# Post-norm residual update shared between the Vector engine and GpSimd, with fused scale-and-gate products staged for three of the eight chunks

A Trainium2 kernel in raw Bass, reviewed for correctness before it was run.

## The reference

~~~python
import functools
import jax, jax.numpy as jnp
from jax import lax
import numpy as np
D_MODEL = 1024
BATCH = 1
SEQ = 128
DEPTH = 2
DEC_BATCH = 1
DEC_SEQ = 512
PAST_LEN = 128
GRID_W = 64
HEAD_DIM = 64
Q_BLOCK = 128
EPS = 1e-6
ROPE_THETA = 10000.0
MIX_WIDTH = D_MODEL
N_EVEN = (DEPTH + 1) // 2
N_ODD = DEPTH // 2
POOL_WINDOWS = (2, 4, 8, 16)
POOL_GROUPS = len(POOL_WINDOWS)
POOL_WIDTH = MIX_WIDTH // 4
POOL_GW = POOL_WIDTH // POOL_GROUPS
B_HEADS = (MIX_WIDTH - POOL_WIDTH) // HEAD_DIM
B_KV = B_HEADS // 3
EVEN_SIZES = (POOL_WIDTH, B_HEADS * HEAD_DIM, B_KV * HEAD_DIM, B_KV * HEAD_DIM)
C_HEADS = MIX_WIDTH // 2 // HEAD_DIM
C_KV = C_HEADS // 4
C_WINDOW = 128
D_HEADS = MIX_WIDTH // 2 // HEAD_DIM
NA_ROWS = 8
NA_COLS = 16
ODD_SIZES = (C_HEADS * HEAD_DIM, C_KV * HEAD_DIM, C_KV * HEAD_DIM,
             D_HEADS * HEAD_DIM, D_HEADS * HEAD_DIM, D_HEADS * HEAD_DIM)
D_FF = 2816
CONV_W = 3
kernel_name = 'hybrid_diffusion_prefix_trunk_step'
def split_cols(u, sizes):
    offs, acc = [], 0
    for s in sizes[:-1]:
        acc += s
        offs.append(acc)
    return jnp.split(u, offs, axis=-1)
def rmsnorm(x, g):
    x32 = x.astype(jnp.float32)
    y = x32 * lax.rsqrt(jnp.mean(x32 * x32, axis=-1, keepdims=True) + EPS)
    return (y * g.astype(jnp.float32)).astype(x.dtype)
def modulation(cvec, w_mod, b_mod):
    m = jax.nn.silu(cvec) @ w_mod + b_mod
    return tuple(t[:, None, :] for t in jnp.split(m, 6, axis=-1))
def axial_rope(n_tokens):
    t = jnp.arange(n_tokens)
    row = (t // GRID_W).astype(jnp.float32)
    col = (t % GRID_W).astype(jnp.float32)
    axis_dim = HEAD_DIM // 2
    inv_freq = ROPE_THETA ** (-jnp.arange(0, axis_dim, 2, dtype=jnp.float32) / axis_dim)
    ang = jnp.concatenate([row[:, None] * inv_freq, col[:, None] * inv_freq], axis=-1)
    return jnp.cos(ang)[None, :, None, :], jnp.sin(ang)[None, :, None, :]
def apply_rope(x, cos, sin):
    x32 = x.astype(jnp.float32)
    x1, x2 = x32[..., 0::2], x32[..., 1::2]
    out = jnp.stack([x1 * cos - x2 * sin, x1 * sin + x2 * cos], axis=-1).reshape(x.shape)
    return out.astype(x.dtype)
def softmax_logits(s, sink):
    if sink is None:
        return jax.nn.softmax(s, axis=-1)
    m = jnp.maximum(jnp.max(s, axis=-1, keepdims=True), sink)
    e = jnp.exp(s - m)
    return e / (jnp.sum(e, axis=-1, keepdims=True) + jnp.exp(sink - m))
def attend_blocked(q, k, v, sink=None):
    Bn, Sq, H, dh = q.shape
    KV = k.shape[2]
    G = H // KV
    scale = dh ** -0.5
    qb = jnp.moveaxis(q.reshape(Bn, Sq // Q_BLOCK, Q_BLOCK, KV, G, dh), 1, 0)
    sink_b = None if sink is None else sink.astype(jnp.float32).reshape(KV, G)[None, :, :, None, None]
    def one_block(qblk):
        s = jnp.einsum('bqkgd,bskd->bkgqs', qblk, k, preferred_element_type=jnp.float32) * scale
        p = softmax_logits(s, sink_b).astype(v.dtype)
        return jnp.einsum('bkgqs,bskd->bqkgd', p, v)
    o = lax.map(one_block, qb)
    return jnp.moveaxis(o, 0, 1).reshape(Bn, Sq, H, dh)
def window_attention(q, k, v, ctx_k, ctx_v, sink):
    Bn, N, H, dh = q.shape
    KV = k.shape[2]
    G = H // KV
    nb = N // Q_BLOCK
    scale = dh ** -0.5
    def band(x):
        xb = jnp.pad(x.reshape(Bn, nb, Q_BLOCK, KV, dh), ((0, 0), (1, 1), (0, 0), (0, 0), (0, 0)))
        return jnp.concatenate([xb[:, :-2], xb[:, 1:-1], xb[:, 2:]], axis=2)
    kb, vb = band(k), band(v)
    qb = q.reshape(Bn, nb, Q_BLOCK, KV, G, dh)
    q_pos = jnp.arange(N).reshape(nb, Q_BLOCK)
    k_pos = (jnp.arange(nb)[:, None] - 1) * Q_BLOCK + jnp.arange(3 * Q_BLOCK)[None, :]
    valid = ((jnp.abs(q_pos[:, :, None] - k_pos[:, None, :]) <= C_WINDOW)
             & (k_pos >= 0)[:, None, :] & (k_pos < N)[:, None, :])
    s_loc = jnp.einsum('bnqkgd,bnskd->bnkgqs', qb, kb, preferred_element_type=jnp.float32) * scale
    s_loc = jnp.where(valid[None, :, None, None], s_loc, -jnp.inf)
    s_ctx = jnp.einsum('bnqkgd,bskd->bnkgqs', qb, ctx_k, preferred_element_type=jnp.float32) * scale
    sink_b = sink.astype(jnp.float32).reshape(KV, G)[None, None, :, :, None, None]
    p = softmax_logits(jnp.concatenate([s_loc, s_ctx], axis=-1), sink_b).astype(v.dtype)
    n_loc = 3 * Q_BLOCK
    o = (jnp.einsum('bnkgqs,bnskd->bnqkgd', p[..., :n_loc], vb)
         + jnp.einsum('bnkgqs,bskd->bnqkgd', p[..., n_loc:], ctx_v))
    return o.reshape(Bn, N, H, dh)
def neighbourhood_attention(q, k, v, ctx_k, ctx_v, rpb):
    Bn, N, H, dh = q.shape
    rows = N // GRID_W
    kh = min(NA_ROWS, rows)
    kw = NA_COLS
    scale = dh ** -0.5
    qg = q.reshape(Bn, rows, GRID_W, H, dh)
    kg = k.reshape(Bn, rows, GRID_W, H, dh)
    vg = v.reshape(Bn, rows, GRID_W, H, dh)
    col = jnp.arange(GRID_W)
    col_start = jnp.clip(col - kw // 2, 0, GRID_W - kw)
    col_idx = col_start[:, None] + jnp.arange(kw)[None, :]
    ix = (col_idx - col[:, None] + NA_COLS - 1)[:, None, :]
    n_loc = kh * kw
    def one_row(r):
        row_start = jnp.clip(r - kh // 2, 0, rows - kh)
        iy = (row_start + jnp.arange(kh) - r + NA_ROWS - 1)[None, :, None]
        bias = rpb[:, iy, ix].reshape(H, GRID_W, n_loc)
        def gather(x):
            xr = lax.dynamic_slice_in_dim(x, row_start, kh, axis=1)
            xn = xr[:, :, col_idx]
            return jnp.swapaxes(xn, 1, 2).reshape(Bn, GRID_W, n_loc, H, dh)
        kn, vn = gather(kg), gather(vg)
        qr = lax.dynamic_index_in_dim(qg, r, axis=1, keepdims=False)
        s_loc = jnp.einsum('bwhd,bwnhd->bhwn', qr, kn, preferred_element_type=jnp.float32) * scale + bias
        s_ctx = jnp.einsum('bwhd,bshd->bhws', qr, ctx_k, preferred_element_type=jnp.float32) * scale
        p = jax.nn.softmax(jnp.concatenate([s_loc, s_ctx], axis=-1), axis=-1).astype(v.dtype)
        return (jnp.einsum('bhwn,bwnhd->bwhd', p[..., :n_loc], vn)
                + jnp.einsum('bhws,bshd->bwhd', p[..., n_loc:], ctx_v))
    out = lax.map(one_row, jnp.arange(rows))
    return jnp.moveaxis(out, 0, 1).reshape(Bn, N, H, dh)
def pool_mixer(a, w_pool, pool_scale):
    Bn, N, _ = a.shape
    a32 = a.reshape(Bn, N, POOL_GROUPS, POOL_GW).astype(jnp.float32)
    csum = jnp.pad(jnp.cumsum(a32, axis=1), ((0, 0), (1, 0), (0, 0), (0, 0)))
    t = jnp.arange(N)[:, None]
    w = jnp.array(POOL_WINDOWS)[None, :]
    lo = jnp.clip(t - w // 2, 0, N)
    hi = jnp.clip(t - w // 2 + w, 0, N)
    grp = jnp.arange(POOL_GROUPS)[None, :]
    win_sum = csum[:, hi, grp] - csum[:, lo, grp]
    mean = win_sum / (hi - lo).astype(jnp.float32)[None, :, :, None]
    pooled = (mean - a32).astype(a.dtype)
    y = jnp.einsum('bngc,gcd->bngd', pooled, w_pool)
    return y.reshape(Bn, N, POOL_WIDTH) * pool_scale
def even_mixer(h, w_in, w_out, w_pool, pool_scale, g_q, g_k, rope=None, ctx=None):
    Bn, N, _ = h.shape
    a, q, k, v = split_cols(h @ w_in, EVEN_SIZES)
    q = rmsnorm(q.reshape(Bn, N, B_HEADS, HEAD_DIM), g_q)
    k = rmsnorm(k.reshape(Bn, N, B_KV, HEAD_DIM), g_k)
    v = v.reshape(Bn, N, B_KV, HEAD_DIM)
    ya = pool_mixer(a, w_pool, pool_scale)
    if ctx is None:
        yb = attend_blocked(q, k, v)
    else:
        cos, sin = rope
        ctx_k, ctx_v = ctx
        yb = attend_blocked(apply_rope(q, cos, sin),
                            jnp.concatenate([apply_rope(k, cos, sin), ctx_k], axis=1),
                            jnp.concatenate([v, ctx_v], axis=1))
    y = jnp.concatenate([ya, yb.reshape(Bn, N, -1)], axis=-1) @ w_out
    return y, (k, v)
def odd_mixer(h, w_in, w_out, sink, rpb, rope=None, ctx=None):
    Bn, N, _ = h.shape
    qc, kc, vc, qd, kd, vd = split_cols(h @ w_in, ODD_SIZES)
    qc = qc.reshape(Bn, N, C_HEADS, HEAD_DIM)
    kc = kc.reshape(Bn, N, C_KV, HEAD_DIM)
    vc = vc.reshape(Bn, N, C_KV, HEAD_DIM)
    qd = qd.reshape(Bn, N, D_HEADS, HEAD_DIM)
    kd = kd.reshape(Bn, N, D_HEADS, HEAD_DIM)
    vd = vd.reshape(Bn, N, D_HEADS, HEAD_DIM)
    if ctx is None:
        yc = attend_blocked(qc, kc, vc, sink)
        yd = attend_blocked(qd, kd, vd)
    else:
        cos, sin = rope
        ck_c, cv_c, ck_d, cv_d = ctx
        yc = window_attention(apply_rope(qc, cos, sin), apply_rope(kc, cos, sin), vc, ck_c, cv_c, sink)
        yd = neighbourhood_attention(qd, kd, vd, ck_d, cv_d, rpb)
    y = jnp.concatenate([yc.reshape(Bn, N, -1), yd.reshape(Bn, N, -1)], axis=-1) @ w_out
    return y, (kc, vc, kd, vd)
def conv_ffn(h, w_in, w_conv, w_out):
    N = h.shape[1]
    u = h @ w_in
    pad = CONV_W // 2
    up = jnp.pad(u, ((0, 0), (pad, pad), (0, 0)))
    u = sum(up[:, j:j + N] * w_conv[j] for j in range(CONV_W))
    gate, val = jnp.split(u, 2, axis=-1)
    return (jax.nn.silu(gate) * val) @ w_out
def trunk_layer(x, mod, g_mix_pre, g_mix_post, g_ffn_pre, g_ffn_post, w_ffn_in, w_ffn_conv, w_ffn_out, mixer):
    shift1, scale1, gate1, shift2, scale2, gate2 = mod
    h = rmsnorm(x, g_mix_pre) * (1 + scale1) + shift1
    y, ctx_state = mixer(h)
    x = x + gate1 * rmsnorm(y, g_mix_post)
    h = rmsnorm(x, g_ffn_pre) * (1 + scale2) + shift2
    x = x + gate2 * rmsnorm(conv_ffn(h, w_ffn_in, w_ffn_conv, w_ffn_out), g_ffn_post)
    return x, ctx_state
def setup_inputs(seed: int = 0) -> dict:
    key = jax.random.key(seed)
    ks = jax.random.split(key, 28)
    def nrm(k, shape, scale=1.0):
        return jax.random.normal(k, shape, jnp.float32) * scale
    even_in = sum(EVEN_SIZES)
    odd_in = sum(ODD_SIZES)
    return {
        'x_prompt': nrm(ks[0], (BATCH, SEQ, D_MODEL)),
        'x_sample': nrm(ks[1], (DEC_BATCH, DEC_SEQ, D_MODEL)),
        'cache_b_k': nrm(ks[2], (DEC_BATCH, N_EVEN, PAST_LEN, B_KV, HEAD_DIM)),
        'cache_b_v': nrm(ks[3], (DEC_BATCH, N_EVEN, PAST_LEN, B_KV, HEAD_DIM)),
        'cache_c_k': nrm(ks[4], (DEC_BATCH, N_ODD, PAST_LEN, C_KV, HEAD_DIM)),
        'cache_c_v': nrm(ks[5], (DEC_BATCH, N_ODD, PAST_LEN, C_KV, HEAD_DIM)),
        'cache_d_k': nrm(ks[6], (DEC_BATCH, N_ODD, PAST_LEN, D_HEADS, HEAD_DIM)),
        'cache_d_v': nrm(ks[7], (DEC_BATCH, N_ODD, PAST_LEN, D_HEADS, HEAD_DIM)),
        'c': nrm(ks[8], (DEC_BATCH, D_MODEL)),
        'c_ctx': nrm(ks[9], (D_MODEL,)),
        'w_mod': nrm(ks[10], (DEPTH, D_MODEL, 6 * D_MODEL), 0.5 * D_MODEL ** -0.5),
        'b_mod': nrm(ks[11], (DEPTH, 6 * D_MODEL), 0.01),
        'g_mix_pre': 1.0 + nrm(ks[12], (DEPTH, D_MODEL), 0.05),
        'g_mix_post': 1.0 + nrm(ks[13], (DEPTH, D_MODEL), 0.05),
        'g_ffn_pre': 1.0 + nrm(ks[14], (DEPTH, D_MODEL), 0.05),
        'g_ffn_post': 1.0 + nrm(ks[15], (DEPTH, D_MODEL), 0.05),
        'w_in_even': nrm(ks[16], (N_EVEN, D_MODEL, even_in), D_MODEL ** -0.5),
        'w_pool': nrm(ks[17], (N_EVEN, POOL_GROUPS, POOL_GW, POOL_GW), POOL_GW ** -0.5),
        'pool_scale': 1.0 + nrm(ks[18], (N_EVEN, POOL_WIDTH), 0.1),
        'g_q_b': 1.0 + nrm(ks[19], (N_EVEN, HEAD_DIM), 0.05),
        'g_k_b': 1.0 + nrm(ks[20], (N_EVEN, HEAD_DIM), 0.05),
        'w_in_odd': nrm(ks[21], (N_ODD, D_MODEL, odd_in), D_MODEL ** -0.5),
        'sink_c': nrm(ks[22], (N_ODD, C_HEADS)),
        'rpb_d': nrm(ks[23], (N_ODD, D_HEADS, 2 * NA_ROWS - 1, 2 * NA_COLS - 1), 0.2),
        'w_mix_out': nrm(ks[24], (DEPTH, MIX_WIDTH, D_MODEL), MIX_WIDTH ** -0.5),
        'w_ffn_in': nrm(ks[25], (DEPTH, D_MODEL, 2 * D_FF), D_MODEL ** -0.5),
        'w_ffn_conv': nrm(ks[26], (DEPTH, CONV_W, 2 * D_FF), CONV_W ** -0.5),
        'w_ffn_out': nrm(ks[27], (DEPTH, D_FF, D_MODEL), D_FF ** -0.5),
    }
def reference(x_prompt, x_sample, cache_b_k, cache_b_v, cache_c_k, cache_c_v, cache_d_k, cache_d_v,
              c, c_ctx, w_mod, b_mod, g_mix_pre, g_mix_post, g_ffn_pre, g_ffn_post,
              w_in_even, w_pool, pool_scale, g_q_b, g_k_b, w_in_odd, sink_c, rpb_d,
              w_mix_out, w_ffn_in, w_ffn_conv, w_ffn_out):
    cos, sin = axial_rope(x_sample.shape[1])
    xp, xs = x_prompt, x_sample
    b_k, b_v, c_k, c_v, d_k, d_v = [], [], [], [], [], []
    for l in range(DEPTH):
        i = l // 2
        ffn = (g_mix_pre[l], g_mix_post[l], g_ffn_pre[l], g_ffn_post[l], w_ffn_in[l], w_ffn_conv[l], w_ffn_out[l])
        mod_p = modulation(c_ctx[None, :], w_mod[l], b_mod[l])
        mod_s = modulation(c, w_mod[l], b_mod[l])
        if l % 2 == 0:
            mix = functools.partial(even_mixer, w_in=w_in_even[i], w_out=w_mix_out[l], w_pool=w_pool[i],
                                    pool_scale=pool_scale[i], g_q=g_q_b[i], g_k=g_k_b[i])
            xp, (kb, vb) = trunk_layer(xp, mod_p, *ffn, mixer=mix)
            xs, _ = trunk_layer(xs, mod_s, *ffn, mixer=functools.partial(
                mix, rope=(cos, sin), ctx=(cache_b_k[:, i], cache_b_v[:, i])))
            b_k.append(kb)
            b_v.append(vb)
        else:
            mix = functools.partial(odd_mixer, w_in=w_in_odd[i], w_out=w_mix_out[l], sink=sink_c[i], rpb=rpb_d[i])
            xp, (kc, vc, kd, vd) = trunk_layer(xp, mod_p, *ffn, mixer=mix)
            xs, _ = trunk_layer(xs, mod_s, *ffn, mixer=functools.partial(
                mix, rope=(cos, sin),
                ctx=(cache_c_k[:, i], cache_c_v[:, i], cache_d_k[:, i], cache_d_v[:, i])))
            c_k.append(kc)
            c_v.append(vc)
            d_k.append(kd)
            d_v.append(vd)
    new_b_k = jnp.stack(b_k, axis=1)
    new_b_v = jnp.stack(b_v, axis=1)
    new_c_k = jnp.stack(c_k, axis=1)
    new_c_v = jnp.stack(c_v, axis=1)
    new_d_k = jnp.stack(d_k, axis=1)
    new_d_v = jnp.stack(d_v, axis=1)
    return (xp, xs, new_b_k, new_b_v, new_c_k, new_c_v, new_d_k, new_d_v)
_drawn_inputs = setup_inputs
def setup_inputs(seed=0):
    import zlib
    import numpy as np
    out = dict(_drawn_inputs(seed))
    spreads = {}
    factors = {'cache_b_k': 4.464,
     'cache_b_v': 3.277,
     'g_mix_post': 2.762,
     'g_ffn_post': 2.929,
     'g_q_b': 8.0,
     'sink_c': 8.0,
     'rpb_d': 3.929}
    for name, (base, spread) in spreads.items():
        noise = np.random.default_rng([zlib.crc32(name.encode()), seed]).standard_normal(out[name].shape)
        drawn = base * np.exp(spread * noise) if base else spread * noise
        out[name] = __import__('jax').numpy.asarray(drawn.astype(out[name].dtype))
    for name, factor in factors.items():
        out[name] = (out[name] * factor).astype(out[name].dtype)
    return out
~~~

## The kernel before

This version passed the check below.

Parts that the change does not touch are left out, as marked.

~~~python
from contextlib import ExitStack
import concourse.bass as bass
from concourse import mybir
from concourse.alu_op_type import AluOpType as ALU
F32 = mybir.dt.float32
F32R = mybir.dt.float32r
ACT = mybir.ActivationFunctionType
AX = mybir.AxisListType
P = 128
D = 1024
KD = D // P
NS = 512
NP = 128
NT = NS + NP
HT = NT // 2
DH = 64
SCALE = DH ** -0.5
BIG = 3e38
EPS = 1e-6
FH = 11
PAD = 8
AW = PAD + NS + 2 * PAD + NP + PAD
AP0 = PAD + NS + 2 * PAD
UW = 1 + NS + 2 + NP + 1
UP0 = 1 + NS + 2
CW = UW - 2
CP0 = UP0 - 1
SLOT = FH * P
CTX0, PR0 = NS, NS + NP
POOL_STEPS = 18
RPB = 15 * 64
UNITS = {}
NU = 0
# ... lines 34 to 37 left out
PHASES = list(UNITS)
ADDED = ((0, "fout1"), (1, "mix"), (1, "fout1"))
JOBS = 10
PAIRS = ([("B", it, i) for it in range(3) for i in range(2)],
         [(kind, it, i) for kind in "CD" for it in range(2) for i in range(2)])
class Job:
    def __init__(self, kind, it, pair, t, half, index, latent, staged):
# ... lines 45 to 57 left out
        self.kslot = 2 if kind == "C" else pair
        self.chunk = 2 * it + pair + {"B": 2, "C": 0, "D": 4}[kind]
        self.head = 2 * it + pair + 4 * half if kind == "C" else 4 * it + 2 * pair + half
        self.v_col = {"B": P * pair + DH * half, "C": DH * half, "D": P + DH * self.head}[kind]
# ... lines 62 to 75 left out
UNITS_OF = attention_units()
def kchunks(phase):
    return FH if phase[1].startswith("fout") else KD
def program(nc, a, o):
    with ExitStack() as ctx:
# ... lines 81 to 90 left out
        def sem(name):
            return ctx.enter_context(nc.semaphore(name))
# ... lines 93 to 122 left out
        gains = sb("gains", [P, 2, 4, KD])
        coef = sb("coef", [P, 2, 2, 4, KD])
        small = sb("small", [P, 2 + 2 + 8])
        pscale = small[:, 0:2]
        gqk = small[:, 2:4]
        sink = small[:, 4:12]
        stat8 = sb("stat8", [P, 3, 4])
        sums = sb("sums", [P, 70, 2])
        sinks = sb("sinks", [P, 20, 2])
        std = sb("std", [P, 8])
        assert place[0] <= 229368, place[0]
        pos = [region_h]
        def over(name, shape, dt=F32):
            n = 4
            for s in shape[1:]:
                n *= s
            t = at(name, shape, dt, pos[0])
            pos[0] += n
            return t
        qh = over("qh", [P, 2, NT], F32R)
        ql = over("ql", [P, 2, NT], F32R)
        kh = over("kh", [P, 3, 6 * P], F32R)
        kl = over("kl", [P, 3, 6 * P], F32R)
        pb3 = over("pb3", [P, 3, NT])
        pb = [pb3[:, 0, :], pb3[:, 1, :], pb3[:, 2, :], pb4[:, :]]
        assert pos[0] <= region_f
        pos[0] = region_h
        mh = over("mh", [P, 2, 1024], F32R)
        ml = over("ml", [P, 2, 1024], F32R)
        pos[0] = region_f
        qk = over("qk", [P, 13, 6 * P])
        v1 = over("v1", [P, 6, NT])
        assert pos[0] <= region_f + 2 * FH * NT * 4
        pos[0] = region_f + 4 * 8448
        v0 = over("v0", [P, 6, 2 * P])
        cwide0 = over("cwide0", [P, 2, 1024])
        ring0 = [over(f"ring0_{b}", [P, 1024])[:, :] for b in range(2)]
        assert pos[0] <= region_f + 2 * FH * NT * 4
        cwide1 = at("cwide1", [P, 2, 1024], F32, region_c)
        product1 = at("product1", [P, 1024], F32, region_c + 8192)[:, :]
        yf = y[:, :, :].rearrange("p k n -> p (k n)")
        def ring(base, n, width, where=work):
            return [where[:, base + i * width:base + (i + 1) * width] for i in range(n)]
        sq = ring(0, 2, NT)
        tn = ring(1280, 2, NT)
        hf = ring(2560, 2, NT)
        acc = tn[0]
        ub = ring(0, 2, UW)
        cb = ring(2 * UW, 2, CW)
        sg = work[:, 2 * UW + 2 * CW:2 * UW + 3 * CW]
        fft = work[:, 2 * UW + 3 * CW:2 * UW + 3 * CW + NT]
        mraw = [work[:, i * 1024:(i + 1) * 1024] for i in range(4)]
        apad = ring(0, 2, AW)
        ptmp = ring(2 * AW, 2, AW)
        icnt = ring(4 * AW, 2, NT)
        erow = ring(0, 4, RPB)
        pts = work[:, 3968:5248].rearrange("p (s n) -> p s n", s=2)
        product0 = work[:, 4096:5120]
        ring1 = [work[:, 2572:2572 + 1024], work[:, 3968:3968 + 1024]]
        mrow = [yf[0:4, i * 512:(i + 1) * 512] for i in range(2)]
        qkf = qk[:, :, :].rearrange("p k n -> p (k n)")
        sq_first = ring(6144, 2, NT, qkf)
        rope_temps = [(ring(6144, 2, NS, qkf), ring(7168, 2, NS, qkf)), (ring(0, 2, NS, yf), ring(1024, 2, NS, yf))]
        hst = spare[:, 16:96].rearrange("p (t n) -> p t n", n=16)
        ps = ctx.enter_context(nc.psum_tensor("ps", [P, 8, 512], F32))
        psf = ps[:, :, :].rearrange("p b n -> p (b n)")
        bankA = [ps[:, 0, 0:HT], ps[:, 2, 0:HT]]
        bankB = [ps[:, 1, 0:HT], ps[:, 3, 0:HT]]
        latent = [ps[:, 0, :], ps[:, 2, :]]
        context = [ps[:, 1, 0:NP], ps[:, 3, 0:NP]]
        turned = [ps[:, 4, :], ps[:, 6, :]]
        turned_ctx = [ps[:, 5, 0:NP], ps[:, 7, 0:NP]]
        statA, statB = ps[:, 5, 0:HT], ps[:, 6, 0:HT]
        token_sums = psf[:, 3072:3072 + NT].rearrange("p (t n) -> p t n", n=P)
        inverse_rows = psf[:, 2048:2048 + NT]
        key_inverse = [psf[:, 3072:3072 + NT], psf[:, 2048:2048 + NT]]
        s_raw = [sem("weights_loaded_0"), sem("weights_loaded_1")]
        s_hi = sem("weights_hi")
        s_lo = sem("weights_lo")
        s_unit = sem("unit_multiplied")
        s_fa = sem("first_half_read")
        s_fb = sem("second_half_read")
        s_const = sem("constants_loaded")
        s_ctx = sem("cached_context_loaded")
        s_ctx1 = sem("cached_context_1_loaded")
        s_cvec = sem("c_loaded")
        s_xk = [sem(f"x_loaded_{k}") for k in range(KD)]
        s_azero = sem("pool_pads_zeroed")
        s_uzero = sem("conv_pads_zeroed")
        s_csilu = sem("c_activated")
# ... lines 213 to 230 left out
        s_row = sem("reciprocal_row_spread")
        s_t = sem("normed_ready")
        s_tu = sem("normed_used")
        s_hh = sem("h_hi")
        s_hl = sem("h_lo")
# ... lines 236 to 282 left out
        CONSTS = [("cos", cos[:, :]), ("sin", sin[:, :]), ("maskd", maskd[:, :]),
# ... lines 284 to 287 left out
        n_const = len(CONSTS)
        def chunk(t, k):
            return t[:, bass.ds(k, 1), :].rearrange("p a n -> p (a n)")
        def part(t, k, f, n):
            return t[:, bass.ds(k, 1), f:f + n].rearrange("p a n -> p (a n)")
        turned_probs = [ps[:, 4, :], ps[:, 7, :]]
        values_bank = ps[:, 6, :]
        def scores_of(job, c0, c1):
            return psf[:, 1024 * job.half + c0:1024 * job.half + c1]
        def mod_col(layer, part, stream):
            c = 48 * layer + 8 * part
            return mod[:, stream, c:c + KD]
        SEG = ((0, 0, NS), (1, NS, NT))
        def norm_index(layer, which):
            return 4 * layer + which
        @block.sync
        def _(sp):
# ... lines 305 to 354 left out
            for n in (22, 23, 24):
                wide(n, n % 2, w8, n, 8)
            sp.wait_ge(s_t, 24)
            chunk_in(26, 1, ring1)
            wide(25, 1, w8, 25, 8)
# ... lines 360 to 408 left out
            for k in range(KD):
                sp.wait_ge(s_tu, 56 + k + 3)
                sp.dma_start(o["x"][:, k * NT:(k + 1) * NT], x[:, k, :]).then_inc(s_outx, 16)
            sp.wait_ge(s_out, 16 * 4)
            sp.wait_ge(s_outx, 16 * KD)
        @block.scalar
        def _(act):
# ... lines 416 to 455 left out
            def load_sqrt():
                nc.scalar.activation(std[:, 5:6], ident[:, 0:1], ACT.Sqrt, bias=EPS)
            def pre_norm(layer, which, begun=False):
                n = norm_index(layer, which)
                part = 0 if which == 0 else 3
# ... lines 461 to 463 left out
                with act.Fori(0, KD // 2) as h:
                    for s in range(2):
                        act.wait_ge(s_t, 2 * h + (8 * n + s + 1))
                        act.wait_ge(s_hl, 2 * h + (hidx + s + 1))
                        for st, f, t in SEG:
                            last = nc.scalar.activation(
                                hf[s][:, f:t], tn[s][:, f:t], ACT.Identity,
                                scale=coef[:, layer, st, which, bass.ds(2 * h + s, 1)],
                                bias=mod_col(layer, part, st)[:, bass.ds(2 * h + s, 1)])
                        last.then_inc(s_tu, 1)
                        act.wait_ge(s_tu, 2 * h + (8 * n + s + 3))
                        nc.scalar.activation(chunk(hh, 2 * h + s), hf[s], ACT.Copy).then_inc(s_hh, 1)
            def post_norm(layer, which, squares):
                n = norm_index(layer, which)
                if layer == 0:
                    act.wait_ge(s_mused, 26 if which == 1 else 80)
                deviation(n)
                if squares:
                    with act.Fori(0, 4) as h:
                        for s in range(2):
                            act.wait_ge(s_tu, 2 * h + (8 * n + s + 3))
                            square(2 * h + s, n + 1, chunk(x, 2 * h + s), s)
            act.wait_ge(s_cvec, 16)
# ... lines 487 to 527 left out
            def head_pair(pair, gain):
                for s in range(2):
# ... lines 530 to 534 left out
                    act.wait_ge(s_fb, 2 * pair + (s + 3))
                    nc.scalar.activation(part(y, c, HT, HT), bankB[s], ACT.Square).then_inc(s_fa, 1)
            act.wait_ge(s_small, 1)
            head_pair(1, gqk[:, 1:2])
# ... lines 539 to 647 left out
            with act.Fori(0, 2) as h:
                unit_pair(h + (p1 + 4), [part(qk, 2 * h + (8 + s), 0, HT) for s in range(2)])
            act.wait_ge(s_unit, 2 * p1 + 12 + 3)
            hi(0, KD, p1 + 7)
# ... lines 652 to 668 left out
            y_phase((1, "mix"), 5, True, True)
            post_norm(1, 1, True)
            pre_norm(1, 2)
            ffn(1)
            post_norm(1, 3, False)
        @block.vector
        def _(dve):
            V = nc.vector
# ... lines 677 to 680 left out
            def mod_chunk(m, b, n, ring, cwide, product):
                dve.wait_ge(s_mch[b], 16 * n)
                dve.wait_ge(s_mused, m)
                for st, out in ((0, product), (1, ring[b])):
                    last = V.scalar_tensor_tensor(out=out, in0=ring[b], scalar=1.0, in1=cwide[:, st, :], op0=ALU.mult,
                                                  op1=ALU.mult, accum_out=mod[:, st, bass.ds(m + 16, 1)])
                last.then_inc(s_mused, 1)
            def finish_mod(m, c0, c1, biased, parts):
                dve.wait_ge(s_mused, m)
                for st in range(2):
                    V.tensor_tensor(mod[:, st, c0:c1], mod[:, st, c0:c1], bmod[:, c0:c1], ALU.add).then_inc(s_modb, 1)
                dve.wait_ge(s_modb, biased)
                for layer, w in parts:
                    for st in range(2):
                        V.scalar_tensor_tensor(out=coef[:, layer, st, w, :], in0=mod_col(layer, (1, 2, 4, 5)[w], st),
                                               scalar=1.0 if w % 2 == 0 else 0.0, in1=gains[:, layer, w, :],
                                               op0=ALU.add, op1=ALU.mult).then_inc(s_coef, 1)
            def run(phase, evac, after=None):
                u0, n = UNITS[phase]
# ... lines 700 to 727 left out
            def copy_b(dsts, s, scale=None):
                f = 0
                for dst in dsts:
# ... lines 731 to 733 left out
                    else:
                        last = V.tensor_scalar(dst, bankB[s][:, f:f + n], scale, None, ALU.mult)
                    f += n
                last.then_inc(s_fb, 1)
            def unit_pair(pair, dsts, k2=KD, after=None, scale=None):
                for s in range(2):
                    dve.wait_ge(s_unit, 2 * pair + (s + 3))
                    copy_b(dsts[s], s, scale)
                    lo(s, k2, 2 * pair + (s + 2))
                    if after is not None:
                        after(pair, s)
            def reciprocal(n):
                dve.wait_ge(s_std, n + 1)
                V.reciprocal(std[:, 0:5], std[:, 0:5]).then_inc(s_rec, 1)
            def scale_row(n, src, k, s):
                dve.wait_ge(s_row, n + 1)
                dve.wait_ge(s_tu, k + (8 * n + 1))
                V.tensor_tensor(tn[s], chunk(src, k), inverse_rows, ALU.mult).then_inc(s_t, 1)
            def rows_then(n, src, use, begun=False):
                for s in range(2):
                    if not begun:
                        scale_row(n, src, s, s)
                with dve.Fori(0, KD // 2 - 1) as h:
                    for s in range(2):
                        use(2 * h + s, s)
                        scale_row(n, src, 2 * h + (s + 2), s)
                for s in range(2):
                    use(KD - 2 + s, s)
            def pre_norm(layer, which, begun=False):
                n = norm_index(layer, which)
                hidx = 8 * (2 * layer + which // 2)
                if not begun:
                    reciprocal(n)
                def low(k, s):
                    dve.wait_ge(s_hh, k + (hidx + 1))
                    V.tensor_tensor(chunk(hl, k), hf[s], chunk(hh, k).bitcast(F32), ALU.subtract).then_inc(s_hl, 1)
                rows_then(n, x, low, begun)
            def post_norm(layer, which):
                n = norm_index(layer, which)
                reciprocal(n)
                def add(k, s):
                    dve.wait_ge(s_t, k + (8 * n + 1))
                    for st, f, t in SEG:
                        xs = part(x, k, f, t - f)
                        last = V.scalar_tensor_tensor(
                            out=xs, in0=tn[s][:, f:t], scalar=coef[:, layer, st, which, bass.ds(k, 1)],
                            in1=xs, op0=ALU.mult, op1=ALU.add)
                    last.then_inc(s_tu, 1)
                rows_then(n, y, add)
            dve.wait_ge(s_cst, 1)
            V.tensor_tensor(cst[:, :, 2:4], csilu[:, :].rearrange("p (k s) -> p k s", s=2), cst[:, :, 0:2].bitcast(F32),
                            ALU.subtract).then_inc(s_cst, 1)
            def mod_rows(n, b):
                dve.wait_ge(s_mod, 4 * n + 6)
                dve.wait_ge(s_mt, n + 1)
                V.tensor_copy(mrow[b], ps[0:4, 2 + b, :]).then_inc(s_mrow, 1)
            def mod_blocks(h, first=False):
                for b in range(2):
                    for s in range(4):
                        dve.wait_ge(s_mhi, 8 * h + (4 * b + s + 1))
                        V.tensor_tensor(ml[:, s % 2, :], mraw[s], mh[:, s % 2, :].bitcast(F32),
                                        ALU.subtract).then_inc(s_mlo, 1)
                        if s == 1 and not (first and b == 0):
                            mod_rows(2 * h + (b - 1), 1 - b)
            mod_blocks(0, True)
            mod_blocks(1)
            reciprocal(0)
            mod_rows(3, 1)
            for s in range(2):
                scale_row(0, x, s, s)
            dve.wait_ge(s_mt, 4 + 2)
            dve.wait_ge(s_const, 16 * n_const)
            V.tensor_scalar(gqk[:, 0:1], gqk[:, 0:1], -SCALE, None, ALU.mult).then_inc(s_small, 1)
            V.tensor_scalar(sink, sink, -1.0, None, ALU.mult).then_inc(s_small, 1)
            V.memset(spare[:, 0:1], 0.0).then_inc(s_zero, 1)
            for st in range(2):
                V.tensor_tensor(mod[:, st, 0:16], ps[:, 1, 0:32].rearrange("p (c s) -> p s c", s=2)[:, st, :],
                                bmod[:, 0:16], ALU.add).then_inc(s_modb, 1)
            dve.wait_ge(s_modb, 2)
            for st in range(2):
                V.scalar_tensor_tensor(out=coef[:, 0, st, 0, :], in0=mod_col(0, 1, st), scalar=1.0, in1=gains[:, 0, 0, :],
                                       op0=ALU.add, op1=ALU.mult).then_inc(s_coef, 1)
            for s in range(2):
                lo(s, KD, s)
            pre_norm(0, 0, True)
            def value_pair(pair, v, col):
                dve.wait_ge(s_unit, 2 * pair + 4)
                V.tensor_copy(v[:, 2:4, bass.ds(col, 2 * P)], ps[:, 1, :].rearrange("p (t n) -> p t n", t=2))
                V.tensor_copy(v[:, 5, bass.ds(col, 2 * P)], ps[:, 2, 0:2 * P]).then_inc(s_fb, 2)
                for s in range(2):
                    lo(s, KD, 2 * pair + (s + 2))
# ... lines 825 to 836 left out
            def rope(c, r, s, temps):
                swapped, straight = temps[0][s], temps[1][s]
                rows = part(qk, c, 0, NS)
                dve.wait_ge(s_fro, r + 1)
                V.stream_shuffle(swapped, rows, [i ^ 1 for i in range(32)]).then_inc(s_fsh, 1)
                V.tensor_tensor(straight, rows, cos[:, :], ALU.mult).then_inc(s_ft2, 1)
                dve.wait_ge(s_fsh, r + 1)
                V.tensor_tensor(swapped, swapped, sin[:, :], ALU.mult).then_inc(s_ft1, 1)
                dve.wait_ge(s_ft1, r + 1)
                dve.wait_ge(s_ft2, r + 1)
                V.tensor_tensor(rows, swapped, straight, ALU.add).then_inc(s_fro, 1)
            def head_pair(pair, gain):
                for s in range(2):
                    c = 2 * pair + (s - 2)
                    dve.wait_ge(s_unit, 2 * pair + (s + 3))
                    copy_b((part(qk, c, HT, NS - HT), part(qk, c, PR0, NP)), s, gain)
                    lo(s, KD, 2 * pair + (s + 2))
                    dve.wait_ge(s_fa, 2 * pair + (s + 3))
# ... lines 855 to 867 left out
            for i in range(2):
                dve.wait_ge(s_frb, i + 1)
                for f, src, w in ((0, 0, NS), (NS, PR0, NP)):
                    rows = qk[:, i, src:src + w]
                    V.tensor_tensor(rows, rows, key_inverse[i][:, f:f + w], ALU.mult).then_inc(s_kn, 1)
            mod_chunk(9, 1, 7, ring0, cwide0, product0)
            value_pair(5, v0, 0)
            def neg_max(job):
# ... lines 876 to 885 left out
                elif job.kind == "C":
                    m0 = job.mask_from
                    V.tensor_tensor_reduce(out=sbuf[:, job.lo:NT], in0=scores_of(job, job.lo, NT),
                                           in1=maskc[:, m0:m0 + NT - job.lo], scale=1.0,
                                           scalar=sink[:, job.head:job.head + 1], op0=ALU.add, op1=ALU.min,
                                           accum_out=negm).then_inc(s_neg, 1)
                    return
                elif not job.prompt:
# ... lines 894 to 896 left out
                    V.tensor_tensor_reduce(out=sbuf[:, 0:NS], in0=scores_of(job, 0, NS), in1=erow[e][:, r0:r0 + NS],
                                           scale=1.0, scalar=BIG, op0=ALU.add, op1=ALU.min,
                                           accum_out=stat8[:, 0, q:q + 1]).then_inc(s_mx, 1)
                    dve.wait_ge(s_mx, job.latent - 80 + 1)
                    least, c0 = stat8[:, 0, q:q + 1], NS
                V.tensor_tensor_reduce(out=sbuf[:, c0:NT], in0=scores_of(job, c0, NT),
                                       in1=zero.to_broadcast([P, NT - c0]), scale=scale, scalar=least, op0=ALU.add,
                                       op1=ALU.min, accum_out=negm).then_inc(s_neg, 1)
            def copy_turned(unit):
# ... lines 906 to 910 left out
            def invert(unit):
# ... lines 912 to 914 left out
                if a.kind == "C":
                    V.tensor_tensor(own, own, sinks[:, a.unit - 30, :], ALU.add).then_inc(s_den, 1)
                    dve.wait_ge(s_den, a.unit - 30 + 1)
                V.reciprocal(own, own).then_inc(s_rinv, 1)
            def take_values(unit):
# ... lines 920 to 923 left out
                dve.wait_ge(s_ot, a.unit + 1)
                V.tensor_tensor(out, out, values_bank[:, P:2 * P], ALU.mult).then_inc(s_oe, 1)
            def attention(layer):
                units = UNITS_OF[layer]
# ... lines 928 to 952 left out
            mix_in_lo(0)
            def y_phase(phase, add, mods=None):
                u0, n = UNITS[phase]
                if mods is not None:
# ... lines 957 to 960 left out
                def f(h, s, u, split):
                    if add:
                        ya = part(y, 2 * h + s, 0, HT)
                        yb = part(y, 2 * h + s, HT, HT)
                        V.tensor_tensor(ya, bankA[s], ya, ALU.add).then_inc(s_fa, 1)
                        V.tensor_tensor(yb, bankB[s], yb, ALU.add).then_inc(s_fb, 1)
                    else:
                        copy_b([part(y, 2 * h + s, HT, HT)], s)
# ... lines 969 to 972 left out
                def add_square(k, s):
                    norm = norm_index(phase[0], 1 if phase[1] == "mix" else 3)
                    dve.wait_ge(s_sq, k + (8 * norm + 1))
                    dve.wait_ge(s_stat, k + (8 * norm + 1))
                    V.tensor_tensor(acc, acc, sq[s], ALU.add).then_inc(s_stat, 1)
                def after_added(h, s):
                    k = 2 * h + s
# ... lines 980 to 987 left out
            def ffn_half(layer, half, mods=None):
# ... lines 989 to 992 left out
                def f(h, s, u, split):
# ... lines 994 to 999 left out
                    V.scalar_tensor_tensor(out=cb[s], in0=ub[s][:, 0:CW], scalar=wconv[:, bass.ds(cu, 1), 0], in1=cb[s],
                                           op0=ALU.mult, op1=ALU.add).then_inc(s_c2, 1)
                    dve.wait_ge(s_c2, cu + 1)
                    V.scalar_tensor_tensor(out=cb[s], in0=ub[s][:, 2:UW], scalar=wconv[:, bass.ds(cu, 1), 2], in1=cb[s],
                                           op0=ALU.mult, op1=ALU.add).then_inc(s_cv, 1)
                    if s == 1:
                        dve.wait_ge(s_cv, cu + 3)
                        dve.wait_ge(s_sg, fp + 2)
                        dve.wait_ge(s_ffl, fp + 1)
                        V.tensor_tensor(fft[:, 0:NS], sg[:, 0:NS], cb[1][:, 0:NS], ALU.mult)
                        V.tensor_tensor(fft[:, NS:NT], sg[:, CP0:CW], cb[1][:, CP0:CW], ALU.mult).then_inc(s_ffm, 1)
                        dve.wait_ge(s_ffh, fp + 1)
                        V.tensor_tensor(chunk(ffl, h), fft, chunk(ffh, h).bitcast(F32), ALU.subtract).then_inc(s_ffl, 1)
                run((layer, f"fin{half}"), f, after if mods is not None else None)
            def mods_mix(i, s):
# ... lines 1015 to 1045 left out
            dve.wait_ge(s_coef, 6)
            post_norm(0, 1)
            pre_norm(0, 2)
            ffn(0)
            post_norm(0, 3)
            pre_norm(1, 0)
            p1 = UNITS[(1, "in")][0] // 2
# ... lines 1053 to 1056 left out
            def qk_pair(h, first, scale=None):
                unit_pair(h + (p1 + first // 2), [(part(qk, 2 * h + (first + s), HT, NS - HT),
                                                   part(qk, 2 * h + (first + s), PR0, NP)) for s in range(2)],
                          scale=scale)
            dve.wait_ge(s_again, 48)
# ... lines 1062 to 1082 left out
            y_phase((1, "mix"), False)
            post_norm(1, 1)
            pre_norm(1, 2)
            ffn(1)
            post_norm(1, 3)
        @block.gpsimd
        def _(pool):
            G = nc.gpsimd
            def stage_k(slot_, chunk_, before):
                G.tensor_copy(kh[:, slot_, :], chunk(qk, chunk_)).then_inc(s_stage, 1)
                pool.wait_ge(s_stage, before + 1)
                G.tensor_tensor(kl[:, slot_, :], chunk(qk, chunk_), kh[:, slot_, :].bitcast(F32),
                                ALU.subtract).then_inc(s_stage, 1)
            staged = [0]
            def stage(kind, it, i, free):
                before = staged[0]
                qc = {"B": 2 + it + 3 * i, "C": 2 * it + i, "D": 2 * it + 4 + i}[kind]
                if free:
                    pool.wait_ge(s_sc, free)
                if kind == "D":
                    pool.wait_ge(s_stage, before)
                    stage_k(i, 2 * it + 8 + i, before)
                    before += 2
                    pool.wait_ge(s_stage, before)
                pieces = ((0, 0, NS), (NS, PR0, NP))
                for f, src, w in pieces:
                    G.tensor_copy(qh[:, i, f:f + w], qk[:, qc, src:src + w]).then_inc(s_stage, 1)
                pool.wait_ge(s_stage, before + 2)
                pool.nop(nofuse=True)
                for f, src, w in pieces:
                    G.tensor_tensor(ql[:, i, f:f + w], qk[:, qc, src:src + w], qh[:, i, f:f + w].bitcast(F32),
                                    ALU.subtract).then_inc(s_stage, 1)
                staged[0] = before + 4
            for name, dst in CONSTS:
                pool.dma_start(dst, a[name]).then_inc(s_const, 16)
            pool.dma_start(qk[:, 0:2, CTX0:PR0], a["kctx0"]).then_inc(s_ctx, 16)
            pool.dma_start(v0[:, 4, :], a["vctx0"]).then_inc(s_ctx, 16)
            pool.wait_ge(s_hl, 8 + 2)
            G.memset(work[:, 0:2 * AW], 0.0).then_inc(s_azero, 1)
            for c in range(2):
                pool.dma_start(icnt[c], a["icnt"][c]).then_inc(s_icnt, 16)
            pool.wait_ge(s_icnt, 32)
            steps = [0]
            def step(ins):
                steps[0] += 1
                ins.then_inc(s_pool, 1)
                pool.wait_ge(s_pool, steps[0])
            for c in range(2):
                pool.wait_ge(s_fa, c + 3)
                pool.wait_ge(s_fb, c + 3)
                t0, t1 = ptmp
                step(G.tensor_tensor(t0[:, 1:AW], apad[c][:, 0:AW - 1], apad[c][:, 1:AW], ALU.add))
                if c == 1:
                    step(G.tensor_tensor(t1[:, 2:AW - 1], t0[:, 1:AW - 2], t0[:, 3:AW], ALU.add))
                    step(G.tensor_tensor(t0[:, 4:AW - 3], t1[:, 2:AW - 5], t1[:, 6:AW - 1], ALU.add))
                w = 1 << (2 * c)
                lo_edge, hi_edge = 2 * w, AW - 2 * w + 1
                step(G.tensor_tensor(t1[64:P, lo_edge:hi_edge], t0[64:P, lo_edge - w:hi_edge - w],
                                     t0[64:P, lo_edge + w:hi_edge + w], ALU.add))
                for f, src, n in ((0, PAD, NS), (NS, AP0, NP)):
                    for rows, t in ((slice(0, 64), t0), (slice(64, P), t1)):
                        step(G.tensor_tensor(icnt[c][rows, f:f + n], t[rows, src:src + n], icnt[c][rows, f:f + n],
                                             ALU.mult))
                    step(G.tensor_tensor(icnt[c][:, f:f + n], icnt[c][:, f:f + n], apad[c][:, src:src + n],
                                         ALU.subtract))
            assert steps[0] == POOL_STEPS
            pool.wait_ge(s_fro, 8 + 2)
            pool.wait_ge(s_unit, 12 + 2)
            for it in range(3):
                for i in range(2):
                    stage("B", it, i, JOBS * (2 * it + i - 1) if it else 0)
            pool.wait_ge(s_stage, 24)
            pool.wait_ge(s_unit, UNITS[(1, "in")][0] + 2)
            pool.dma_start(qk[:, 8:13, CTX0:PR0], a["kctx1"]).then_inc(s_ctx1, 16)
            pool.dma_start(v1[:, 4, :], a["vctx1"]).then_inc(s_ctx1, 16)
            pool.wait_ge(s_hl, 24 + 2)
            def load_bias(e, head):
                pool.dma_start(erow[e], a["rpb"][head]).then_inc(s_eload[e], 16)
            def mask_bias(e, n):
                pool.wait_ge(s_eload[e], 16 * n)
                r = erow[e].rearrange("p (r c) -> p r c", c=64)
                G.tensor_tensor(r, maskd[:, :].unsqueeze(1).to_broadcast([P, 15, 64]), r,
                                ALU.subtract).then_inc(s_e, 1)
            for e in range(4):
                load_bias(e, e)
            pool.wait_ge(s_again, 48)
            pool.wait_ge(s_fro, 13 + 2)
            pool.wait_ge(s_unit, UNITS[(1, "mix")][0] + 2)
            for i in range(2):
                stage("C", 0, i, 0)
            for e in range(4):
                mask_bias(e, 1)
            for i in range(2):
                stage("C", 1, i, 60 + JOBS * (i + 1))
            for i in range(2):
                stage("D", 0, i, 60 + JOBS * (i + 3))
            for i in range(2):
                pool.wait_ge(s_neg, JOBS * (10 + i + 1))
                for half in range(2):
                    load_bias(2 * i + half, 4 + 2 * i + half)
                stage("D", 1, i, JOBS * (10 + i + 1))
                pool.wait_ge(s_stage, staged[0])
                for half in range(2):
                    mask_bias(2 * i + half, 2)
        @block.tensor
        def _(pe):
            T = nc.tensor
            for s, credit in ((s_unit, 2), (s_fa, 2), (s_fb, 2), (s_mod, 2), (s_mt, 2), (s_stat, 2), (s_tu, 2), (s_hl, 2),
                              (s_fro, 2), (s_cv, 2), (s_sg, 1), (s_ffm, 1), (s_ffl, 1)):
                pe.sem_inc(s, credit)
            def unit(s, u, kk, hi, lo):
                pe.wait_ge(s_lo, u + 1)
                pe.wait_ge(s_fa, u + 1)
                pe.wait_ge(s_fb, u + 1)
                for k in range(kk):
                    for n, (w, h) in enumerate(((whi, hi), (whi, lo), (wlo, hi))):
                        st, sp_ = k == 0 and n == 0, k == kk - 1 and n == 2
                        T.matmul(bankA[s], slot(w, s, k), h[:, k, 0:HT], start=st, stop=sp_)
                        last = T.matmul(bankB[s], slot(w, s, k), h[:, k, HT:NT], start=st, stop=sp_)
                last.then_inc(s_unit, 1)
            def first_down(u, f0):
                pe.wait_ge(s_lo, u + 1)
                pe.wait_ge(s_fa, u + 1)
                pe.wait_ge(s_fb, u + 1)
                for k in range(FH):
                    pe.wait_ge(s_ffl, f0 + k + 2)
                    for n, (w, h) in enumerate(((whi, ffh), (whi, ffl), (wlo, ffh))):
                        st, sp_ = k == 0 and n == 0, k == FH - 1 and n == 2
                        T.matmul(bankA[0], slot(w, 0, k), h[:, k, 0:HT], start=st, stop=sp_)
                        last = T.matmul(bankB[0], slot(w, 0, k), h[:, k, HT:NT], start=st, stop=sp_)
                last.then_inc(s_unit, 1)
            def unit_v(s, u):
                pe.wait_ge(s_lo, u + 1)
                pe.wait_ge(s_fa, u + 1)
                pe.wait_ge(s_fb, u + 1)
                for t in range(5):
                    out = latent[s][:, t * P:(t + 1) * P] if t < 4 else context[s]
                    for k in range(KD):
                        for n, (w, h) in enumerate(((whi, hh), (whi, hl), (wlo, hh))):
                            last = T.matmul(out, h[:, k, t * P:(t + 1) * P], slot(w, s, k),
                                            start=k == 0 and n == 0, stop=k == KD - 1 and n == 2)
                last.then_inc(s_unit, 1)
            def pair_v(u, between=None):
                pe.wait_ge(s_lo, u + 2)
                pe.wait_ge(s_fa, u + 2)
                pe.wait_ge(s_fb, u + 2)
                for t in range(5):
# ... lines 1230 to 1256 left out
            def spread(n):
                pe.wait_ge(s_rec, n + 1)
                if n:
                    pe.wait_ge(s_t, 8 * n)
                for t in range(5):
                    ins = T.matmul(inverse_rows[:, t * P:(t + 1) * P], std[:, t:t + 1].to_broadcast([P, P]), ident[:, :],
                                   start=True, stop=True)
                ins.then_inc(s_row, 1)
# ... lines 1265 to 1303 left out
            def pair_chunk(k):
                for s in range(2):
                    for n, (w, h) in enumerate(((whi, hh), (whi, hl), (wlo, hh))):
                        st, sp_ = k == 0 and n == 0, k == KD - 1 and n == 2
                        T.matmul(bankA[s], slot(w, s, k), h[:, k, 0:HT], start=st, stop=sp_)
                        last = T.matmul(bankB[s], slot(w, s, k), h[:, k, HT:NT], start=st, stop=sp_)
                    if k == KD - 1:
                        last.then_inc(s_unit, 1)
# ... lines 1312 to 1477 left out
def kernel(x_prompt, x_sample, cache_b_k, cache_b_v, cache_c_k, cache_c_v, cache_d_k, cache_d_v,
# ... lines 1479 to 1550 left out
    small_in = np.concatenate([cols(pool_scale[0]), np.tile(g_q_b[0], 2)[:, None], np.tile(g_k_b[0], 2)[:, None],
# ... lines 1552 to 1575 left out
    ins = {n: nc.dram_tensor(f"in_{n}", t.shape, F32, kind="ExternalInput").ap() for n, t in arrays.items()}
    outs = {n: nc.dram_tensor(f"out_{n}", s, F32, kind="ExternalOutput").ap() for n, s in shapes.items()}
# ... lines 1578 to 1589 left out
~~~

## The change

The gated residual update after each mixer and FFN ran wholly on the Vector engine, at two passes per chunk. For chunks 1, 3 and 5, Vector now forms `y * coef * inverse_rows` in one fused pass into a spare work buffer, and GpSimd adds that buffer into `x`. Chunks 0, 2, 4, 6 and 7 stay on Vector. The existing counters `s_t` and `s_tu` still advance by eight per norm, so the other engines keep their waits.

~~~diff
--- before.py
+++ after.py
@@ -166,8 +166,9 @@
         sq = ring(0, 2, NT)
         tn = ring(1280, 2, NT)
         hf = ring(2560, 2, NT)
         acc = tn[0]
+        gated_home = {1: tn[1], 3: hf[1], 5: tn[1]}
         ub = ring(0, 2, UW)
         cb = ring(2 * UW, 2, CW)
         sg = work[:, 2 * UW + 2 * CW:2 * UW + 3 * CW]
         fft = work[:, 2 * UW + 3 * CW:2 * UW + 3 * CW + NT]
@@ -778,9 +779,23 @@
                         last = V.scalar_tensor_tensor(
                             out=xs, in0=tn[s][:, f:t], scalar=coef[:, layer, st, which, bass.ds(k, 1)],
                             in1=xs, op0=ALU.mult, op1=ALU.add)
                     last.then_inc(s_tu, 1)
-                rows_then(n, y, add)
+                def gated(k, home):
+                    dve.wait_ge(s_tu, 8 * n + k)
+                    for st, f, t in SEG:
+                        last = V.scalar_tensor_tensor(
+                            out=home[:, f:t], in0=part(y, k, f, t - f), scalar=coef[:, layer, st, which, k:k + 1],
+                            in1=inverse_rows[:, f:t], op0=ALU.mult, op1=ALU.mult)
+                    last.then_inc(s_t, 1)
+                for k in (0, 2, 4):
+                    scale_row(n, y, k, 0)
+                    gated(k + 1, gated_home[k + 1])
+                    add(k, 0)
+                for k in (6, 7):
+                    scale_row(n, y, k, k - 6)
+                for k in (6, 7):
+                    add(k, k - 6)
             dve.wait_ge(s_cst, 1)
             V.tensor_tensor(cst[:, :, 2:4], csilu[:, :].rearrange("p (k s) -> p k s", s=2), cst[:, :, 0:2].bitcast(F32),
                             ALU.subtract).then_inc(s_cst, 1)
             def mod_rows(n, b):
@@ -1151,11 +1166,18 @@
             for it in range(3):
                 for i in range(2):
                     stage("B", it, i, JOBS * (2 * it + i - 1) if it else 0)
             pool.wait_ge(s_stage, 24)
+            def post_norm(n):
+                for k in (1, 3, 5):
+                    pool.wait_ge(s_t, 8 * n + k + 1)
+                    pool.wait_ge(s_tu, 8 * n + k + 2)
+                    G.tensor_tensor(chunk(x, k), chunk(x, k), gated_home[k], ALU.add).then_inc(s_tu, 1)
+            post_norm(1)
             pool.wait_ge(s_unit, UNITS[(1, "in")][0] + 2)
             pool.dma_start(qk[:, 8:13, CTX0:PR0], a["kctx1"]).then_inc(s_ctx1, 16)
             pool.dma_start(v1[:, 4, :], a["vctx1"]).then_inc(s_ctx1, 16)
+            post_norm(3)
             pool.wait_ge(s_hl, 24 + 2)
             def load_bias(e, head):
                 pool.dma_start(erow[e], a["rpb"][head]).then_inc(s_eload[e], 16)
             def mask_bias(e, n):
@@ -1183,8 +1205,10 @@
                 stage("D", 1, i, JOBS * (10 + i + 1))
                 pool.wait_ge(s_stage, staged[0])
                 for half in range(2):
                     mask_bias(2 * i + half, 2)
+            for n in (5, 7):
+                post_norm(n)
         @block.tensor
         def _(pe):
             T = nc.tensor
             for s, credit in ((s_unit, 2), (s_fa, 2), (s_fb, 2), (s_mod, 2), (s_mt, 2), (s_stat, 2), (s_tu, 2), (s_hl, 2),
~~~

## The check

The check is the build for the chip, then a run in the instruction-level simulator with its race detector on. The run must end, and the outputs must be finite and agree with the reference within bounds. The ways it can end:

A. it passes
B. a data race: two accesses to the same memory (SBUF, PSUM or DRAM) that nothing orders, a PSUM bank conflict among them
C. a semaphore race: a wait that different increments can meet, or an increment or clear that is not ordered with a wait and can change what the wait sees
D. deadlock or hang: instructions wait on each other for ever, whether the build finds the cycle, the simulator stops, or the run times out
E. NaN or inf turns up in an output or on the way
F. wrong values: finite, but they differ from the reference by more than the check allows
G. a read of memory that was never written or still holds another tile's data, or an access out of bounds
H. the build refuses the kernel: no space, an operand or instruction that the hardware rules do not allow, or a check of the builder such as low-precision accumulation
I. the chip stops the program with an error

## The review, before the run

**Arithmetic and operands.** `gated` computes (y·coef)·inv where the old path computed (y·inv)·coef, so only rounding differs. Each instruction has one PSUM input, and `SEG` splits it at column 512, the bank boundary of `inverse_rows`. GpSimd touches only SBUF (`x`, `tn[1]`, `hf[1]`). Shapes are [128, 640] fp32. Safe.

**s_t.** Only DVE increments it, in order: scale 0, gated 1, scale 2, gated 3, scale 4, gated 5, scale 6, scale 7. That is eight per norm. `spread`'s `pe.wait_ge(s_t, 8 * n)` therefore still covers every reader of `inverse_rows`. Safe.

**Coef and inverse_rows.** `gated` does not wait on `s_row`, but `scale_row` just before it does. That wait chains through `s_rec` to the Vector work before it. Safe.

**Homes.**
- `tn[1]` is work[1920:2560] and `hf[1]` is work[3200:3840].
- `hf[1]` overlaps `icnt`, `sg`, `fft`, `erow[3]` and `ring1[0]`.
- The pooled, FFN and attention uses finish before the y statistics.
- The visible `ring1` load follows `s_t >= 24`, and norm 3 follows `s_mused >= 80`.
- Reuse of `tn[1]` by gated 5 waits for 8n+5, which needs add 0, Pool 1 and add 2.
- scale 7 waits for 8n+8, which needs Pool 5.
- Safe as far as the shown lines go.

**Deadlock.** Pool's `post_norm(3)` follows a wait for all layer-0 units, which are finished by then. `post_norm(1)` follows the B staging. Norms 5 and 7 come after the last bias work. No cycle found.

**s_tu.** The total is right: credit 2 plus eight per norm. The order of the increments is the problem. Before the change DVE made every post-norm increment in chunk order, so 8n+k+3 meant that chunks 0..k were updated. Now DVE and Pool both increment.

Take n = 1, which starts at 10.
- add(0) brings the count to 11.
- Pool's chunk 1 waits for `8 * n + k + 2` = 11 and then adds one.
- DVE goes on at once. scale_row(2) waits for 2+8+1 = 11.
- gated(3) waits for `8 * n + k` = 11 and writes `hf[1]`, not `tn[1]`.
- add(2) waits only on `s_t >= 11`, then increments `s_tu`.
- Nothing orders add(2) after Pool's chunk 1, so the step from 11 to 12 can come from either.

ACT's unchanged loop waits `2 * h + (8 * n + s + 3)`. For chunk 1 that is 12, and it then squares `chunk(x, 1)`. Add(0) plus add(2) can meet this wait while Pool is still writing that chunk.

The same happens at 14 for chunk 3. Pool 3 and add(4) are both released at 13 and neither waits for the other. scale_row(4) at 13, scale_row(6) at 15 and scale_row(7) at 16 bring the engines together again, so chunks 2, 4, 5, 6 and 7 are sound.

The output loop has the same fault in norm 7: `sp.wait_ge(s_tu, 56 + k + 3)` at k = 1 and k = 3.

**Likely timing.** Pool's 640-element two-input add costs about 2.6 cycles per element, near 1.4 µs, by the Trainium skill's GPSIMD Engine Reference. DVE needs five instructions, roughly 2.5 µs, before add(2) completes. Pool probably increments first, so values would come out right in that run. What a detector should then report is the ambiguous wait on `s_tu`, not overlapping accesses to `x`. If port contention delays Pool, the same hole becomes a direct race on `x`.

**Least trust.** The wait in `gated(3)` and `gated(5)` together with ACT's per-chunk `s_tu` waits. A separate semaphore for Pool's adds, waited on by ACT and SP, and by DVE before it reuses `tn[1]`, would close it. Making add(2) and add(4) wait for the preceding Pool add would also do.

Chances: A 13, B 18, C 61, D 2, E 1, F 2, G 1, H 1, I 1.
Forecast: C.

## The result

The version failed with a semaphore race.

~~~text
SemaphoreRace: Activation (I-1350) waits for semaphore $146 normed_used >= 12, which can be met by Pool (I-6569) (incremented it to 12) and also by DVE (I-4152) (incremented it to 13): on hardware the wait may pass after either.
~~~

## The repair

A later version passed the same check. Against the failing version:

~~~diff
--- before.py
+++ after.py
@@ -784,21 +784,23 @@
                     dve.wait_ge(s_tu, 8 * n + k)
                     for st, f, t in SEG:
                         last = V.scalar_tensor_tensor(
                             out=home[:, f:t], in0=part(y, k, f, t - f), scalar=coef[:, layer, st, which, k:k + 1],
                             in1=inverse_rows[:, f:t], op0=ALU.mult, op1=ALU.mult)
                     last.then_inc(s_t, 1)
                 for k in (0, 2, 4):
                     scale_row(n, y, k, 0)
                     gated(k + 1, gated_home[k + 1])
+                    dve.wait_ge(s_tu, 8 * n + k + 2)
                     add(k, 0)
                 for k in (6, 7):
                     scale_row(n, y, k, k - 6)
+                dve.wait_ge(s_tu, 8 * n + 8)
                 for k in (6, 7):
                     add(k, k - 6)
             dve.wait_ge(s_cst, 1)
             V.tensor_tensor(cst[:, :, 2:4], csilu[:, :].rearrange("p (k s) -> p k s", s=2), cst[:, :, 0:2].bitcast(F32),
                             ALU.subtract).then_inc(s_cst, 1)
             def mod_rows(n, b):
                 dve.wait_ge(s_mod, 4 * n + 6)
                 dve.wait_ge(s_mt, n + 1)
                 V.tensor_copy(mrow[b], ps[0:4, 2 + b, :]).then_inc(s_mrow, 1)
~~~

## Which parts matter

Each of these was run through the same check:

- only the part of the repair at lines 793 to 793 (from `add(k, 0)`) of the failing version: passed the check
- only the part of the repair at lines 796 to 796 (from `for k in (6, 7):`) of the failing version: failed with a semaphore race, as before

## Why

The fault is a counting wait on `s_tu` whose increments come from two engines with no fixed order. The old post-norm made all eight increments on the Vector engine, in chunk order. A wait for 8n+k+3 then meant that chunks 0 to k of `x` were updated. The change gives chunks 1, 3 and 5 to GpSimd, through `G.tensor_tensor(chunk(x, k), chunk(x, k), gated_home[k], ALU.add).then_inc(s_tu, 1)`, but leaves the readers' thresholds as they were.

Take n = 1. The credit of 2 and norm 0's eight increments put the count at 10.

1. `add(0, 0)` brings it to 11.
2. That releases GpSimd's chunk 1, whose wait is `8 * n + k + 2` = 11. Its increment is due to make 12.
3. The same 11 releases `scale_row` for chunk 2 (2+8+1 = 11) and `gated(3)` (8+3 = 11).
4. `add(2, 0)` follows. It waits only on `s_t` for 2+8+1 = 11, which `scale_row` for chunk 2 supplies. It then increments `s_tu`.

Nothing makes step 4 wait for GpSimd's increment, so either engine can take the count from 11 to 12. The Scalar engine waits for `2 * h + (8 * n + s + 3)`, which is 12 at n = 1, h = 0, s = 1, and then squares `chunk(x, 1)`. Among the printed `s_tu` waits of that engine, this is the one that gives 12. The tool reports exactly this: Pool "incremented it to 12" and DVE "incremented it to 13", either of which can meet the wait. In that run GpSimd came first.

The same arithmetic applies to chunk 3, where GpSimd's chunk 3 and `add(4, 0)` are both free to run at 13. It also applies in norm 7 to the output loop's `sp.wait_ge(s_tu, 56 + k + 3)` at k = 1 and 3. The tool message names only the wait for 12, so the runs do not show those separately.

The part of the repair that cures it is `dve.wait_ge(s_tu, 8 * n + k + 2)` ahead of `add(k, 0)`, which passed alone.

- For k = 2 and n = 1 it waits for 12, which needs `add(0, 0)` and GpSimd's chunk 1.
- For k = 4 it waits for 14, which also needs `add(2, 0)` and GpSimd's chunk 3.
- For k = 0 it waits for the norm's starting value, 10, and orders nothing between the two engines inside the norm.

The increments now run 0, 1, 2, 3, 4, 5, 6, 7 in one order, so every old threshold has its old meaning again. This is a cure, not only silence for the checker. Its price is that Vector waits for GpSimd before `add(2, 0)` and `add(4, 0)`.

The line `dve.wait_ge(s_tu, 8 * n + 8)` did not help: alone, it failed as before. It is also redundant. `scale_row` for chunk 7 already waits for 7 + 8n + 1 = 8n+8, and both final adds come after it.

The runs do not settle whether Vector would ever overtake GpSimd in practice. They also give no time cost for the added wait.

## On a chip

It can do harm on a chip: if `add(2, 0)` increments before GpSimd finishes chunk 1, the Scalar engine can square a chunk that is not yet fully updated, and in norm 7 the output DMA can store one, and nothing in the printed code checks for it. The tool message says the wait may pass after either increment, and the Trainium skill's "SBUF — State Buffer" page says a GpSimd instruction that reads SBUF can be fully blocked by a Vector instruction with two SBUF inputs, as `add` has, if the Vector one starts first. No chip run is shown, and how often it would happen is not known.

## The review in hindsight

The review found the fault and chose the right letter. The deciding step was to treat `s_tu` as an order and not only as a total: "The total is right: credit 2 plus eight per norm. The order of the increments is the problem." It then put numbers on n = 1 and found that "add(2) waits only on `s_t >= 11`, then increments `s_tu`."

From there it named the threshold 12, the Scalar engine as the one that waits, and the two engines, all of which appear in the tool message. It also expected GpSimd to increment first, so that the report would be an ambiguous wait and not overlapping accesses to `x`. The message's counts, 12 for Pool and 13 for DVE, agree.

The second remedy it offered, "Making add(2) and add(4) wait for the preceding Pool add would also do," is the part of the repair that passed alone. Its statement that scale 7 waits for 8n+8 explains why the repair's other line changes nothing. The first remedy, a separate semaphore for GpSimd's adds, was not run. No flaw shows in its account of the fault.

## What to carry to other kernels

When work that increments a counting semaphore is split over two engines, a correct total is not enough. For each reader's threshold, list every set of increments that can reach it, and check that each increment guarding the data is in all of those sets and that the wait cannot be met by different increments. If another engine can supply the same count, make it wait for the earlier increment before its own, as the passing repair does here. On a semaphore that only counts up, an added wait whose threshold an earlier wait on it in the same instruction stream already demands orders nothing new.
